# A change to a kernel

A Trainium2 kernel in raw Bass for eight cores. Each change is traced through the code before it is run; then its result is given, and at the end why.

## The inputs

From the reference program:

~~~python
D_MODEL = 1024
BATCH = 16
SEQ = 2048
DEPTH = 1
DEC_BATCH = 16
DEC_SEQ = 4096
PAST_LEN = 128
N_HEADS = 8
QK_NOPE_DIM = 64
QK_ROPE_DIM = 32
QK_DIM = QK_NOPE_DIM + QK_ROPE_DIM
V_HEAD_DIM = 64
Q_LORA_RANK = 256
KV_LORA_RANK = 128
ATTN_WIDTH = N_HEADS * V_HEAD_DIM
ROPE_THETA = 10000.0
Q_BLOCK = 128
LRU_WIDTH = D_MODEL
LRU_BLOCKS = 8
LRU_BLOCK_DIM = LRU_WIDTH // LRU_BLOCKS
CONV_WIDTH = 4
LRU_C = 8.0
N_DIRECTIONS = 2
D_FF = 2816
FFN_RESIDUAL = 0.5
N_SUBLAYERS = 3
EPS = 1e-6
SPLIT_POINTS = (
    Q_LORA_RANK,
    Q_LORA_RANK + KV_LORA_RANK,
    Q_LORA_RANK + KV_LORA_RANK + QK_ROPE_DIM,
    Q_LORA_RANK + KV_LORA_RANK + QK_ROPE_DIM + LRU_WIDTH,
    Q_LORA_RANK + KV_LORA_RANK + QK_ROPE_DIM + 2 * LRU_WIDTH,
    Q_LORA_RANK + KV_LORA_RANK + QK_ROPE_DIM + 2 * LRU_WIDTH + D_MODEL,
)
COMBINED_WIDTH = Q_LORA_RANK + KV_LORA_RANK + QK_ROPE_DIM + 2 * LRU_WIDTH + 2 * D_MODEL
kernel_name = "hybrid_mla_rglru_macaron_encoder"
def setup_inputs(seed: int = 0) -> dict:
    key = jax.random.key(seed)
    ks = jax.random.split(key, 32)
    f32 = jnp.float32
    def normal(k, shape, scale):
        return jax.random.normal(k, shape, f32) * scale
    u = jax.random.uniform(ks[24], (DEPTH, N_DIRECTIONS, LRU_WIDTH), f32, minval=0.9, maxval=0.999)
    a_base = u ** (1.0 / LRU_C)
    lru_lambda = jnp.log(a_base) - jnp.log1p(-a_base)
    return {
        "x_prompt": normal(ks[0], (BATCH, SEQ, D_MODEL), 1.0),
        "x_sample": normal(ks[1], (DEC_BATCH, DEC_SEQ, D_MODEL), 1.0),
        "c_prompt": normal(ks[2], (BATCH, D_MODEL), 1.0),
        "c_sample": normal(ks[3], (DEC_BATCH, D_MODEL), 1.0),
        "w_ada": normal(ks[4], (DEPTH, D_MODEL, N_SUBLAYERS * 3 * D_MODEL), 0.5 * D_MODEL ** -0.5),
        "b_ada": normal(ks[5], (DEPTH, N_SUBLAYERS * 3 * D_MODEL), 0.02),
        "g_pre": 1.0 + normal(ks[6], (DEPTH, N_SUBLAYERS, D_MODEL), 0.05),
        "g_post": 1.0 + normal(ks[7], (DEPTH, N_SUBLAYERS, D_MODEL), 0.05),
        "w_ffn1_gu": normal(ks[8], (DEPTH, D_MODEL, 2 * D_FF), D_MODEL ** -0.5),
        "w_ffn1_down": normal(ks[9], (DEPTH, D_FF, D_MODEL), D_FF ** -0.5),
        "w_in": normal(ks[10], (DEPTH, D_MODEL, COMBINED_WIDTH), D_MODEL ** -0.5),
        "g_q_norm": 1.0 + normal(ks[11], (DEPTH, Q_LORA_RANK), 0.05),
        "g_kv_norm": 1.0 + normal(ks[12], (DEPTH, KV_LORA_RANK), 0.05),
        "w_q_b": normal(ks[13], (DEPTH, Q_LORA_RANK, N_HEADS * QK_DIM), Q_LORA_RANK ** -0.5),
        "w_kv_b": normal(ks[14], (DEPTH, KV_LORA_RANK, N_HEADS * (QK_NOPE_DIM + V_HEAD_DIM)), KV_LORA_RANK ** -0.5),
        "w_attn_o": normal(ks[15], (DEPTH, ATTN_WIDTH, D_MODEL), ATTN_WIDTH ** -0.5),
        "conv_w": normal(ks[16], (DEPTH, CONV_WIDTH, LRU_WIDTH), CONV_WIDTH ** -0.5),
        "conv_b": normal(ks[17], (DEPTH, LRU_WIDTH), 0.02),
        "lru_w_a": normal(ks[18], (DEPTH, N_DIRECTIONS, LRU_BLOCKS, LRU_BLOCK_DIM, LRU_BLOCK_DIM), LRU_BLOCK_DIM ** -0.5),
        "lru_b_a": normal(ks[19], (DEPTH, N_DIRECTIONS, LRU_WIDTH), 0.1),
        "lru_w_i": normal(ks[20], (DEPTH, N_DIRECTIONS, LRU_BLOCKS, LRU_BLOCK_DIM, LRU_BLOCK_DIM), LRU_BLOCK_DIM ** -0.5),
        "lru_b_i": normal(ks[21], (DEPTH, N_DIRECTIONS, LRU_WIDTH), 0.1),
        "lru_lambda": lru_lambda,
        "w_lru_o": normal(ks[22], (DEPTH, LRU_WIDTH, D_MODEL), LRU_WIDTH ** -0.5),
        "w_out": normal(ks[23], (DEPTH, D_MODEL, D_MODEL), D_MODEL ** -0.5),
        "w_ffn2_gu": normal(ks[25], (DEPTH, D_MODEL, 2 * D_FF), D_MODEL ** -0.5),
        "w_ffn2_down": normal(ks[26], (DEPTH, D_FF, D_MODEL), D_FF ** -0.5),
    }
~~~

## The kernel

This version passes the check below. Parts that the changes do not touch are left out, as marked.

~~~python
import contextlib
import collections
import numpy as np
import concourse.bass as bass
import concourse.mybir as mybir
from concourse.bass_utils import run_bass_kernel_spmd
from concourse.ap import AP
F32, BF16 = mybir.dt.float32, mybir.dt.bfloat16
AF = mybir.ActivationFunctionType
ALU = mybir.AluOpType
D = 1024
T = 512
DFF = 2816
NH = 8
NOC_FF = DFF // 128
# ... lines 16 to 22 stand in the diff
                 "seq", "t_end", "t_start")
    def __init__(self, eng, fn, dma_key):
        self.eng = eng
        self.fn = fn
        self.deps = []
        self.dma_waits = []
        self.signal = False
# ... lines 30 to 36 left out
class Prog:
# ... lines 38 to 62 left out
    def add(self, eng, fn, r=(), w=(), dma_key=None):
# ... lines 64 to 66 left out
        seen = set()
# ... lines 68 to 95 left out
    def flush(self):
# ... lines 97 to 102 left out
        for op in ops:
            wd = self.waited[op.eng]
            need = {}
            for d in op.deps:
                s = self.esem[d.eng]
# ... lines 108 to 125 left out
        def emit_stream(engname, eng):
            for op in by_eng[engname]:
                for s, cnt in op.waits:
                    eng.wait_ge(s, cnt)
                ins = op.fn(eng)
                if op.dma_key is not None:
                    ins.then_inc(dsem[op.dma_key], 16)
                elif op.signal:
                    ins.then_inc(esem[op.eng], 1)
            wd = waited[engname]
            for s, cnt in finals:
                if wd.get(s.name, 0) < cnt:
                    wd[s.name] = cnt
                    eng.wait_ge(s, cnt)
# ... lines 140 to 155 left out
class Req:
    __slots__ = ("eng", "fn", "r", "w", "dur", "dma_key", "prio", "tbl", "nbytes", "ready", "co", "n")
    def __init__(self, eng, fn, r, w, dur, dma_key=None, tbl=None, nbytes=0, prio=None):
        self.eng = eng
        self.fn = fn
        self.r = list(r)
        self.w = list(w) + [k for k in self.r if isinstance(k, tuple) and k[0] == "ps" and k not in w]
        self.dur = dur
        self.dma_key = dma_key
        self.tbl = tbl
        self.nbytes = nbytes
        self.prio = prio
        self.ready = 0.0
        self.co = None
        self.n = 0
# ... lines 171 to 173 left out
        self.bufs = bufs
# ... lines 175 to 183 left out
class Sched:
# ... lines 185 to 196 left out
    def spawn(self, gen, prio, name):
        self.live += 1
        self.advance(Co(gen, prio, name), None)
    def signal(self, ev, n=1):
        c = self.events.get(ev, 0) + n
        self.events[ev] = c
        ws = self.event_wait.get(ev)
        if ws:
            go = [x for x in ws if x[1] <= c]
            self.event_wait[ev] = [x for x in ws if x[1] > c]
            for co, _ in go:
                self.advance(co, None)
# ... lines 209 to 232 left out
    def advance(self, co, value):
        while True:
# ... lines 235 to 240 left out
            if isinstance(q, Req):
# ... lines 242 to 245 left out
                pe_in = q.eng == "pe"
                for d in self.P.hazards(q.r, q.w):
                    e = d.t_end
                    if d.eng == q.eng:
# ... lines 250 to 256 stand in the diff
                    t += 0.5
                q.ready = t
# ... lines 259 to 288 left out
        bk = None
# ... lines 290 to 307 left out
    def run(self):
        P = self.P
        cache = {}
        while True:
# ... lines 312 to 318 left out
            q = bq
            self.pending[be].remove(q)
            dur = q.dur
            if be == "act" and q.tbl is not None and self.table not in self.TABLES[q.tbl]:
# ... lines 323 to 332 stand in the diff
                self.busy[be] += dur
                end = bs + dur
            op = P.add(q.eng, q.fn, q.r, q.w, q.dma_key)
            op.t_end = end
# ... lines 337 to 339 left out
        if self.live:
            for ev, ws in self.event_wait.items():
# ... lines 342 to 344 left out
def acq(pool, ticket=None, n=1):
    return ("acq", pool, ticket, n)
def need(ev, n=1):
    return ("need", ev, n)
U_UP = 8 * 256
U_DN = NOC_FF * 128
U_W = 2 * 8 * 128
U_M = 2 * 12 * 128
# ... lines 353 to 358 stand in the diff
    gu = np.stack([wg, wu], axis=3)
    gu = gu.transpose(2, 1, 0, 3, 4)
    dn = w_dn.reshape(NOC_FF, 128, 8, 128).transpose(2, 1, 0, 3)
# ... lines 362 to 375 left out
    wq = np.concatenate([wqb[..., 0:64].reshape(2, 128, 512), wqb[..., 64:80].reshape(2, 128, 128),
                         wqb[..., 80:96].reshape(2, 128, 128)], axis=-1).transpose(1, 0, 2)
    parts["wq"] = np.ascontiguousarray(wq).ravel()
    wkv = inp["w_kv_b"][0].reshape(128, NH, 128)
# ... lines 380 to 423 left out
    first = ap2[:, 0:1]
# ... lines 425 to 433 left out
def build(seq_lens, order, wsize, woffs, coltile=True):
# ... lines 435 to 437 left out
    NS = len(seq_lens)
    SMAX = max(seq_lens)
    tiles = {}
    g = 0
    for s, S in enumerate(seq_lens):
        tiles[s] = []
        for ti in range(S // T):
# ... lines 445 to 447 left out
        return nc.dram_tensor(name, list(shape), dt, kind="ExternalInput").ap()
    def dscr(name, shape, dt):
        return nc.dram_tensor(name, list(shape), dt, kind="Internal").ap()
# ... lines 451 to 472 left out
    V_d = [dscr("V%d" % s, [4, 128, S // 128, 128], BF16) for s, S in enumerate(seq_lens)]
# ... lines 474 to 482 left out
    with stack:
# ... lines 484 to 486 left out
        S_ = Sched(P)
        def sb(name, shape, dt):
            return stack.enter_context(nc.sbuf_tensor("sb_" + name, list(shape), dt))
        def mkpool(name, n, shape, dt):
# ... lines 491 to 508 stand in the diff
        l_rr = sb("l_rr", [128, 1024], F32)
        l_ii = sb("l_ii", [128, 1024], F32)
        l_a2 = sb("l_a2", [128, 1024], F32)
        l_hf = sb("l_hf", [128, 1024], F32)
        l_wg = sb("l_wg", [128, 4, 128], BF16)
        l_st = sb("l_st", [128, 2], F32)
        ones_b = sb("ones_b", [128, 128], BF16)
        twos_b = sb("twos_b", [128, 128], BF16)
        modp = sb("modp", [128, 3, 3, NS, 8], F32)
# ... lines 518 to 528 left out
        wq_s = sb("wq_s", [128, 2, 768], BF16)
        wkv_s = sb("wkv_s", [128, 1024], BF16)
# ... lines 531 to 536 left out
        def bk(i, h):
            return ("ps", 2 * i + h)
        def rel(pool, *idx):
# ... lines 540 to 545 stand in the diff
            if bias is not None:
                kw["bias"] = bias
                np_ += 1
            if scale is not None:
                kw["scale"] = scale
                if not isinstance(scale, float):
                    np_ += 1
            tbl = {AF.Exp: "exp", AF.Tanh: "tanh", AF.Ln: "ln", AF.Sqrt: "sqrt", AF.Silu: "silu"}.get(func)
            dur = 0.19 + 0.09 * np_ + n / 1200.0
            return Req("act", lambda e: e.activation(out=out, in_=in_, func=func, **kw), r, w, dur, tbl=tbl)
        def cpy(eng, out, in_, r, w, n=512, fast=1.0):
            if eng == "act":
                return act(out, in_, AF.Identity, r, w, n)
            return Req(eng, lambda e: e.tensor_copy(out=out, in_=in_), r, w, 0.17 + n / 960.0 / fast)
        def tt(eng, out, in0, in1, op, r, w, n=512, fast=1.0):
            dur = 0.17 + n / 960.0 / fast if eng == "dve" else 0.3 + n / 430.0
            return Req(eng, lambda e: e.tensor_tensor(out=out, in0=in0, in1=in1, op=op), r, w, dur)
        def ts(eng, out, in0, s1, s2, op0, op1, r, w, n=512, fast=1.0):
            dur = 0.2 + n / 960.0 / fast if eng == "dve" else 0.3 + n / 600.0
            return Req(eng, lambda e: e.tensor_scalar(out=out, in0=in0, scalar1=s1, scalar2=s2, op0=op0, op1=op1),
                       r, w, dur)
# ... lines 567 to 569 left out
        def dma(out, in_, key, r, w, nbytes, q="sp", prio=None):
            return Req(q, lambda e: e.dma_start(out=out, in_=in_), r, w, 0.0, dma_key=key, nbytes=nbytes, prio=prio)
        def memset(eng, ap, val, w):
            return Req(eng, lambda e: e.memset(ap, val), (), w, 0.3)
        def gelem(pool, i):
            return (pool.name, i)
        def setup():
# ... lines 577 to 588 left out
            yield act(lam[:], lam[:], AF.Exp, ["lam"], ["lam"], 16, scale=-1.0)
            yield act(lam[:], lam[:], AF.Ln, ["lam", "one_c"], ["lam"], 16, bias=one_c[:, 0:1])
            yield ts("dve", nsp[:], lam[:], -8.0, None, ALU.mult, ALU.bypass, ["lam"], ["nsp"], 16)
# ... lines 592 to 598 stand in the diff
        def mods():
            yield need("sc")
# ... lines 601 to 632 left out
                    wb_d[o:o + 128 * usz].rearrange("(p n) -> p n", p=128))
        def consts():
            for name, dst, n in (("wq", wq_s[:].rearrange("p a n -> p (a n)"), 1536), ("wkv", wkv_s[:], 1024)):
                src, _ = wsrc(name, 0, n)
                yield dma(dst, src, "c_" + name, (), [name], 128 * n * 4, q="pool")
        UNIT = {"up1": ("up1", U_UP), "dn1": ("dn1", U_DN), "W": ("win", U_W), "M": ("wm", U_M), "O": ("wout", U_O),
                "up2": ("up2", U_UP), "dn2": ("dn2", U_DN)}
        seen_w = set()
        def wload(sub):
            for n, (kind, u) in enumerate(sub):
                name, usz = UNIT[kind]
                wi = yield acq(WS)
# ... lines 645 to 656 left out
        wq = collections.deque()
        wcount = [0]
        def next_w():
            wcount[0] += 1
# ... lines 661 to 669 stand in the diff
            rel(PS, sl)
            yield act(rt[:], rt[:], AF.Exp, [("h", out)], [("h", out)], 512, scale=-0.5)
        def accum(acc, bi):
# ... lines 673 to 675 left out
        def n0(a, ticket):
# ... lines 677 to 695 left out
            for p in range(4):
                gi = yield acq(GP)
                gt = GP.bufs[gi]
                yield dma(two(gt[:]), x_d[g][:, 2 * p:2 * p + 2, :], ("g", gi), (), [("g", gi)], 524288)
                yield tt("dve", two(gt[:]), two(gt[:]), bc2(HP.bufs[hi][:]), ALU.mult, [("g", gi), ("h", hi)], [("g", gi)], 1024)
                for k in range(2):
                    fc = 2 * p + k
                    yield act(HT.bufs[ht][:, fc, :], gt[:, k * 512:(k + 1) * 512], AF.Identity,
                              [("g", gi), ("modp", 0, 1), ("modp", 0, 0)], [("ht", ht, fc)], 512,
                              scale=modp[:, 0, 1, s, fc:fc + 1], bias=modp[:, 0, 0, s, fc:fc + 1])
                    S_.signal(("hT0", a, "k"))
                rel(GP, gi)
            rel(HP, hi)
        hts = {}
        def n0_all(jobs):
            for a, ticket in jobs:
                yield from n0(a, ticket)
        def norm_mid(job, ft, acc, j, eps, epsk, xsrc, xkey, xdst, dkey, jn, ticket, name):
# ... lines 714 to 745 left out
            for p in range(4):
                gi = yield acq(GP)
                gt = GP.bufs[gi]
                yield tt("dve", two(gt[:]), f[:, 2 * p:2 * p + 2, :], bc2(HP.bufs[hi][:]), ALU.mult,
                         [("ft", ft, p), ("h", hi)], [("g", gi)], 1024)
                for k in range(2):
                    fc = 2 * p + k
                    yield act(HT.bufs[ht][:, fc, :], gt[:, k * 512:(k + 1) * 512], AF.Identity,
                              [("g", gi), ("modp", jn, 1), ("modp", jn, 0)], [("ht", ht, fc)], 512,
                              scale=modp[:, jn, 1, s, fc:fc + 1], bias=modp[:, jn, 0, s, fc:fc + 1])
                    S_.signal((name, job, "k"))
                rel(GP, gi)
            rel(HP, hi)
            rel(FT, ft)
        def norm_out(job, ft, acc):
            s, ti, t0, g = job
            f = FT.bufs[ft]
            hi = yield acq(HP)
# ... lines 764 to 779 left out
        PR_NORM, PR_EV, PR_ATT, PR_L, PR_MAIN, PR_BG = 0.0, 0.5, 1.0, 1.2, 2.0, 3.0
# ... lines 781 to 790 left out
        def u_up(job, kind, name):
# ... lines 792 to 795 left out
            for oc in range(NOC_FF):
                yield next_w()
                wi = wq.popleft()
# ... lines 799 to 809 stand in the diff
        def sq_evac(sl, ft, p, st):
# ... lines 811 to 823 left out
        def u_down(job, kind, ticket, done):
# ... lines 825 to 827 left out
            for p in range(4):
                sl = yield acq(PS)
                for h in range(2):
# ... lines 831 to 841 stand in the diff
        acn = [0]
        def lat(job, sl0, sl1):
            s, ti, t0, g = job
            S = seq_lens[s]
# ... lines 846 to 854 left out
            yield cpy("act", k_[0:48, :], pp[sl1][0:48, 512:1024], [bk(sl1, 1)], [("h", hkr)], 512)
            rel(PS, sl1)
            bq, bkv = yield acq(BP, None, 2)
# ... lines 858 to 866 stand in the diff
            yield act(rt[:], pp[sl][:], AF.Ln, [bk(sl, 0), bk(sl, 1), "eps"], [("g", gr)], 1024, bias=eps_t[:, 0:1],
                      scale=1.0 / 256)
            rel(PS, sl)
            yield act(rt[:], rt[:], AF.Exp, [("g", gr)], [("g", gr)], 1024, scale=-0.5)
            cqn = BP.bufs[bq]
# ... lines 872 to 879 left out
            gcs = yield acq(GP)
            cs = GP.bufs[gcs]
            yield dma(two(cs[:]), rope_d[ti], ("g", gcs), (), [("g", gcs)], 524288)
# ... lines 883 to 900 stand in the diff
            pk2 = [bk(sl, 0), bk(sl, 1)]
            yield tt("dve", two(G1[:]), two(pp[sl][:]), bc2(c_), ALU.mult, pk2 + [("g", gcs)], [("g", g1)], 1024)
            yield tt("dve", two(G2[:]), two(pp[sl][:]), bc2(s_), ALU.mult, pk2 + [("g", gcs)], [("g", g2)], 1024)
            rel(PS, sl)
            bo = yield acq(BP)
# ... lines 906 to 923 left out
            yield dma(KR_d[s][:, t0:t0 + T].rearrange("(a p) t -> p a t", a=2), two(B[0:16, :]), ("bst", bo), [("b", bo)],
                      [("KR", s, ti)], 32768)
            rel(BP, bo)
# ... lines 927 to 944 stand in the diff
                    outs.append((V_d[s][:, :, kc, :].rearrange("j p e -> p j e"), ("V", s, kc)))
                S_.spawn(lat_store(sl, outs, ("QKV", s)), PR_EV, "vst")
            rel(BP, bkv)
        def lat_store(sl, outs, ev):
            bo = yield acq(BP)
# ... lines 950 to 960 left out
        def w_evac(job, sl, kind, c):
# ... lines 962 to 992 left out
            S_.signal(ev)
        def u_W(job):
            yield need(("hTb", job))
            ht = hts.pop(("hTb", job))
            h = HT.bufs[ht]
            keep = []
            for u in range(N_W):
                yield next_w()
                wi = wq.popleft()
# ... lines 1002 to 1012 stand in the diff
                    if u == 1:
                        S_.spawn(lat(job, keep[0], keep[1]), PR_EV, "lat")
# ... lines 1015 to 1045 left out
        def u_M(job, tk_mg, tk_ft):
# ... lines 1047 to 1052 left out
            for u in range(4):
# ... lines 1054 to 1057 left out
                wi = wq.popleft()
                wv = WS.bufs[wi][:, 0:U_M].rearrange("p (a k n) -> p a k n", a=2, k=12)
# ... lines 1060 to 1072 stand in the diff
            S_.signal("otfree")
            ft = yield acq(FT, tk_ft)
            tk = tk_hT[job]
# ... lines 1076 to 1079 left out
            for p in range(4):
                yield next_w()
                wi = wq.popleft()
# ... lines 1083 to 1093 stand in the diff
        def lru():
            yield need("setup")
            for s in order:
                S = seq_lens[s]
# ... lines 1098 to 1100 left out
                for c in range(8):
                    src, _ = wsrc("wlg", c, U_LG)
                    yield dma(l_wg[:].rearrange("p a n -> p (a n)"), src, "l_wg", (), ["l_wg"], 262144 * 2, q="pool")
                    for d in range(2):
                        for bi in range(nb):
                            b = bi if d == 0 else nb - 1 - bi
                            t0 = b * 1024
                            if d == 0:
                                lo = max(t0 - 1, 0)
                                hi = min(t0 + 1026, S)
                                o = lo - (t0 - 1)
                                yield dma(l_xl[:, o:o + hi - lo], XL_d[s][:, c, lo:hi], "l_xl",
# ... lines 1113 to 1123 left out
                            else:
                                if bi > 0:
                                    yield dma(l_xc[:], XC_d[s][:, c, t0:t0 + 1024], "l_xc", [("XC", s, c, b)], ["l_xc"], 524288)
                                yield dma(l_hf[:], HF_d[s][:, c, t0:t0 + 1024], "l_hf", [("HF", s, c, b)], ["l_hf"], 524288)
                                yield dma(l_xl[:, 0:1024], GY_d[s][:, c, t0:t0 + 1024], "l_gy",
                                          [("GY", s, ti, c // 2 * 2) for ti in (2 * b, 2 * b + 1)], ["l_xl"], 262144)
# ... lines 1130 to 1138 stand in the diff
                            yield act(l_a2[:], l_rr[:], AF.Exp, ["l_rr", "nsp"], ["l_a2"], 1024,
                                      scale=nsp[:, d, c:c + 1], bias=nsp[:, d, c:c + 1])
                            yield act(l_rr[:], l_rr[:], AF.Exp, ["l_rr", "nsp2"], ["l_rr"], 1024,
                                      scale=nsp2[:, d, c:c + 1], bias=nsp2[:, d, c:c + 1])
# ... lines 1143 to 1158 left out
                            else:
                                yield tt("pool", l_a2[:], l_a2[:], l_hf[:], ALU.add, ["l_a2", "l_hf"], ["l_a2"], 1024)
                                yield stt(l_xcb[:], l_a2[:], 0.5, l_xl[:, 0:1024], ALU.mult, ALU.mult, ["l_a2", "l_xl"],
                                          ["l_xcb"], 1024)
                                g0 = tiles[s][2 * b][3]
                                yield dma(HY_d[g0:g0 + 2, :, c, :].rearrange("g p t -> p g t"), two(l_xcb[:]), "l_yst",
                                          ["l_xcb"], [("HY", s, b, c)], 262144)
                                S_.signal(("HY", s, b))
        QSCALE = 96.0 ** -0.5
        pairs = [(s, j) for s in order for j in range(4)]
        CH = 1024
        def kv_load():
            yield need("setup")
            for n, (s, j) in enumerate(pairs):
                S = seq_lens[s]
                yield need(("QKV", s), 8 * (S // T))
                for ch in range(SMAX // CH):
                    if n > 0:
                        yield need(("kfree", n - 1, ch))
                    if ch < S // CH:
# ... lines 1179 to 1182 left out
                        for hl in range(2):
                            yield dma(Kp[64:96, hl, c0:c0 + CH], KR_d[s][:, c0:c0 + CH], ("kld", ch),
                                      [("KR", s, ti) for ti in tis], [("K", ch, hl)], 65536)
                        S_.signal(("kld", n, ch))
# ... lines 1187 to 1194 stand in the diff
            for n, (s, j) in enumerate(pairs):
                S = seq_lens[s]
# ... lines 1197 to 1215 left out
        def att_qk():
            nq = 0
            nn = 0
            for n, (s, j) in enumerate(pairs):
                S = seq_lens[s]
                nkc = S // 128
                tl = tiles[s]
                for (_, ti, t0, g) in tl:
                    nq += 1
                    yield need("qld", nq)
                    qi = qq.popleft()
                    qb = QB.bufs[qi]
                    for kc in range(nkc):
                        ch = kc // 8
                        if ti == 0 and kc % 8 == 0:
# ... lines 1231 to 1240 stand in the diff
                            S_.signal(("kfree", n, ch))
# ... lines 1242 to 1270 stand in the diff
                S = seq_lens[s]
                nkc = S // 128
                tl = tiles[s]
# ... lines 1274 to 1299 stand in the diff
        jobs = []
        for k in range(len(o) + 1):
# ... lines 1302 to 1312 left out
        units = []
        pend = None
        for kind, t in jobs:
# ... lines 1316 to 1324 left out
            else:
                units.append(("M", t))
                if pend is not None:
                    units.append(pend)
                units.append(("up2", t))
                pend = ("dn2", t)
        units.append(pend)
        sub = []
        tk_h = 0
        tk_f = 0
        tk_hT, tk_hTb, tk_hy, tk_mg, tk_ft = {}, {}, {}, {}, {}
        n0_jobs, m_jobs = [], []
        for kind, t in units:
# ... lines 1338 to 1341 left out
            elif kind == "up2":
                sub += [("up2", u) for u in range(NOC_FF)]
                tk_hT[t] = tk_h
                tk_h += 1
            elif kind == "W":
                sub += [("W", u) for u in range(N_W)]
                tk_hTb[t] = tk_h
                tk_h += 1
            elif kind == "M":
                sub += [("M", u) for u in range(4)] + [("O", u) for u in range(4)]
                m_jobs.append((t, tk_h))
# ... lines 1353 to 1434 left out
~~~

## The check

Each version is built for the chip and then run in the instruction-level simulator with its race detector on. The run must end, and the outputs must be finite and agree with the reference within bounds. A version can fail by a data race, a semaphore race, a deadlock, NaN or inf, wrong values, a read of memory that it has not written, or a refusal by the build. The simulator fills memory that was never written with NaN and refuses most reads of bytes that still belong to an earlier tile. The race detector takes semaphore waits and drains, with what follows from them, as order. Queue order serves between TensorE's matmuls and transposes, except in the row-tile case below; on another engine it does not order a compute instruction's write after an earlier compute instruction's read, whatever the distance. It also counts as data races, when nothing orders them, two engines on one PSUM bank and 32-partition quadrant, reads included; two matmuls from different row tiles of one tiling mode into one bank and quadrant; and two Pool instructions in which different Q7 cores both read or both write the same 16 partitions, the cores being counted from each operand's start partition. A wait on an engine's compute instruction covers its earlier compute instructions. Most reads of SBUF or PSUM bytes last written under another tensor's name are refused, padding included.

## Change 1, to the kernel above

~~~diff
--- before.py
+++ after.py
@@ -16,7 +16,7 @@
 EPS = 1e-6
 N_CORES = 8
 BIG = 1e18
-T_MM = 0.24
+T_MM = 0.225
 T_SEM = 0.15
 class _Op:
     __slots__ = ("eng", "fn", "deps", "dma_waits", "signal", "count", "dma_key", "dma_count", "waits",
@@ -250,7 +250,7 @@
                         if pe_in:
                             continue
                     elif d.dma_key is None:
-                        e += T_SEM + (0.35 if pe_in else 0.0)
+                        e += T_SEM + (0.3 if pe_in else 0.0) + (0.25 if d.eng == "pe" else 0.0)
                     if e > t:
                         t = e
                 if q.eng == "sp" and t > 0:
@@ -323,10 +323,10 @@
                 self.table = self.TABLES[q.tbl][0]
                 dur += 1.3
             if q.dma_key is not None:
-                issue = 0.07 if be == "sp" else 0.6
+                issue = 0.36 if be == "sp" else 0.9
                 self.eng_free[be] = bs + issue
-                self.dma_free = max(self.dma_free, bs) + q.nbytes / 200e3
-                end = max(self.dma_free, bs + 2.0) + (0.5 if be == "sp" else 1.5)
+                self.dma_free = max(self.dma_free, bs) + q.nbytes / 205e3
+                end = max(self.dma_free + 1.7, bs + 2.5) + (0.0 if be == "sp" else 1.5)
                 self.busy[be] += issue
             else:
                 self.eng_free[be] = bs + dur
@@ -353,6 +353,7 @@
 U_O = 2 * 8 * 128
 U_LG = 4 * 128
 N_W = 18
+N_HP, N_BP, N_PT, N_GP, N_WS = 4, 6, 3, 4, 4
 def _ffn_layout(w_gu, w_dn):
     wg = w_gu[:, :DFF].reshape(8, 128, NOC_FF, 128)
     wu = w_gu[:, DFF:].reshape(8, 128, NOC_FF, 128)
@@ -491,18 +492,19 @@
             return Pool(name, [sb("%s%d" % (name, i), shape, dt) for i in range(n)])
         pp = [stack.enter_context(nc.psum_tensor("pp%d" % i, [128, 1024], F32)) for i in range(4)]
         PS = Pool("ps", pp)
-        WS = mkpool("ws", 4, [128, U_M], BF16)
+        WS = mkpool("ws", N_WS, [128, U_M], BF16)
         HT = mkpool("ht", 2, [128, 8, T], BF16)
         FT = mkpool("ft", 2, [128, 8, T], F32)
         AC = mkpool("ac", 1, [128, NOC_FF, T], BF16)
-        GP = mkpool("g", 4, [128, 1024], F32)
-        HP = mkpool("h", 5, [128, 512], F32)
-        BP = mkpool("b", 6, [128, 1024], BF16)
-        PT = mkpool("pt", 4, [128, 1024], BF16)
+        GP = mkpool("g", N_GP, [128, 1024], F32)
+        HP = mkpool("h", N_HP, [128, 512], F32)
+        BP = mkpool("b", N_BP, [128, 1024], BF16)
+        PT = mkpool("pt", N_PT, [128, 1024], BF16)
         QB = mkpool("q", 2, [128, 2, T], BF16)
         OTb = sb("otb", [128, 4, T], BF16)
-        Kp = sb("Kp", [128, 2, SMAX], BF16)
-        Vp = sb("Vp", [128, SMAX // 128, 128], BF16)
+        KV = sb("KV", [128, 2 * SMAX + SMAX // 128 * 192], BF16)
+        Kp = KV[:, 0:2 * SMAX].rearrange("p (h t) -> p h t", h=2)
+        Vp = KV[:, 2 * SMAX:2 * SMAX + SMAX // 128 * 192].rearrange("p (k e) -> p k e", e=192)
         l_xl = sb("l_xl", [128, 1028], BF16)
         l_xc = sb("l_xc", [128, 1024], F32)
         l_xcb = sb("l_xcb", [128, 1024], BF16)
@@ -540,6 +542,22 @@
             S_.release(pool, *idx)
         def mm(out, lhsT, rhs, start, stop, r, w, dur=T_MM):
             return Req("pe", lambda e: e.matmul(out, lhsT, rhs, start=start, stop=stop), r, w, dur)
+        def mmg(items, r, w, dur=None):
+            def fn(e):
+                ins = None
+                for out, lhsT, rhs, start, stop in items:
+                    ins = e.matmul(out, lhsT, rhs, start=start, stop=stop)
+                return ins
+            return Req("pe", fn, r, w, T_MM * len(items) if dur is None else dur)
+        def chain(out, wv, rv, n, r, w, step=4, first=None):
+            k = 0
+            while k < n:
+                m = 1 if first is not None else min(step, n - k)
+                if first is not None:
+                    yield first(k)
+                yield mmg([(out, wv(i), rv(i), i == 0, i == n - 1) for i in range(k, k + m)],
+                          [x for i in range(k, k + m) for x in r(i)], w)
+                k += m
         def act(out, in_, func, r, w, n=512, bias=None, scale=None):
             kw = {}
             np_ = 0
@@ -592,7 +610,8 @@
             yield ts("dve", nsp2[:], lam[:], -4.0, None, ALU.mult, ALU.bypass, ["lam"], ["nsp2"], 16)
             lf = lrubh[:].rearrange("p a b c -> p (a b c)")
             yield ts("dve", lf, lf, 0.5, None, ALU.mult, ALU.bypass, ["lrubh"], ["lrubh"], 32)
-            yield memset("pool", Kp[96:128, :, :].rearrange("p h t -> p (h t)"), 0.0, ["kpad"])
+            yield memset("pool", KV[96:128, 0:2 * SMAX], 0.0, ["kpad"])
+            yield memset("pool", Vp[:, :, 64:128], 1.0, ["vones"])
             for i in range(2):
                 yield memset("pool", QB.bufs[i][96:128, :, :].rearrange("p h t -> p (h t)"), 0.0, [("qpad", i)])
             S_.signal("setup")
@@ -661,9 +680,8 @@
             return need("w", wcount[0])
         def rstd(acc, width, dim, eps, epsk, out):
             sl = yield acq(PS)
-            for h in range(width):
-                yield mm(pp[sl][:, 0:512], ones_b[:, :], BP.bufs[acc][:, h * 512:(h + 1) * 512], h == 0, h == width - 1,
-                         [("b", acc), "ones"], [bk(sl, 0)])
+            yield mmg([(pp[sl][:, 0:512], ones_b[:, :], BP.bufs[acc][:, h * 512:(h + 1) * 512], h == 0, h == width - 1)
+                       for h in range(width)], [("b", acc), "ones"], [bk(sl, 0)])
             rel(BP, acc)
             rt = HP.bufs[out]
             yield act(rt[:], pp[sl][:, 0:512], AF.Ln, [bk(sl, 0), epsk], [("h", out)], 512, bias=eps[:, 0:1], scale=1.0 / dim)
@@ -799,11 +817,9 @@
                 wv = WS.bufs[wi][:, 0:U_UP].rearrange("p (k n) -> p k n", k=8)
                 sl = yield acq(PS)
                 for hf in range(2):
-                    for kc in range(8):
-                        if oc == 0 and hf == 0:
-                            yield need((name, job, "k"), kc + 1)
-                        yield mm(pp[sl][:, hf * 512:(hf + 1) * 512], wv[:, kc, hf * 128:(hf + 1) * 128], h[:, kc, :],
-                                 kc == 0, kc == 7, [("ws", wi), ("ht", ht, kc)], [bk(sl, hf)])
+                    yield from chain(pp[sl][:, hf * 512:(hf + 1) * 512], lambda k: wv[:, k, hf * 128:(hf + 1) * 128],
+                                     lambda k: h[:, k, :], 8, lambda k: [("ws", wi), ("ht", ht, k)], [bk(sl, hf)],
+                                     first=(lambda k: need((name, job, "k"), k + 1)) if oc == 0 and hf == 0 else None)
                 rel(WS, wi)
                 S_.spawn(up_evac(sl, oc), PR_EV, "upev")
             rel(HT, ht)
@@ -831,11 +847,9 @@
                     yield next_w()
                     wi = wq.popleft()
                     wv = WS.bufs[wi][:, 0:U_DN].rearrange("p (k n) -> p k n", k=NOC_FF)
-                    for kc in range(NOC_FF):
-                        if p == 0 and h == 0:
-                            yield need(("ac", kc), acn[0])
-                        yield mm(pp[sl][:, h * 512:(h + 1) * 512], wv[:, kc, :], AC.bufs[0][:, kc, :], kc == 0,
-                                 kc == NOC_FF - 1, [("ws", wi), ("ac", kc)], [bk(sl, h)])
+                    yield from chain(pp[sl][:, h * 512:(h + 1) * 512], lambda k: wv[:, k, :], lambda k: AC.bufs[0][:, k, :],
+                                     NOC_FF, lambda k: [("ws", wi), ("ac", k)], [bk(sl, h)],
+                                     first=(lambda k: need(("ac", k), acn[0])) if p == 0 and h == 0 else None)
                     rel(WS, wi)
                 S_.spawn(sq_evac(sl, ft, p, st), PR_EV, "dnev")
             rel(AC, 0)
@@ -858,9 +872,8 @@
             yield act(BP.bufs[bq][:], cqt[:], AF.Square, [("g", gcq)], [("b", bq)], 1024)
             yield act(BP.bufs[bkv][:, 0:512], ckv[:], AF.Square, [("h", hkv)], [("b", bkv)], 512)
             sl = yield acq(PS)
-            for h in range(2):
-                yield mm(pp[sl][:, 0:512], ones_b[:, :], BP.bufs[bq][:, h * 512:(h + 1) * 512], h == 0, h == 1,
-                         [("b", bq), "ones"], [bk(sl, 0)])
+            yield mmg([(pp[sl][:, 0:512], ones_b[:, :], BP.bufs[bq][:, h * 512:(h + 1) * 512], h == 0, h == 1)
+                       for h in range(2)], [("b", bq), "ones"], [bk(sl, 0)])
             yield mm(pp[sl][:, 512:1024], twos_b[:, :], BP.bufs[bkv][:, 0:512], True, True, [("b", bkv), "twos"], [bk(sl, 1)])
             gr = yield acq(GP)
             rt = GP.bufs[gr]
@@ -883,18 +896,15 @@
             c_, s_ = cs[:, 0:512], cs[:, 512:1024]
             for q2 in range(2):
                 sl = yield acq(PS)
-                for h in range(2):
-                    j = 2 * q2 + h
-                    for kc in range(2):
-                        yield mm(pp[sl][:, h * 512:(h + 1) * 512], wq_s[:, kc, j * 128:(j + 1) * 128],
-                                 cqn[:, kc * 512:(kc + 1) * 512], kc == 0, kc == 1, ["wq", ("b", bq)], [bk(sl, h)])
+                yield mmg([(pp[sl][:, h * 512:(h + 1) * 512], wq_s[:, kc, (2 * q2 + h) * 128:(2 * q2 + h + 1) * 128],
+                            cqn[:, kc * 512:(kc + 1) * 512], kc == 0, kc == 1) for h in range(2) for kc in range(2)],
+                          ["wq", ("b", bq)], [bk(sl, 0), bk(sl, 1)])
                 S_.spawn(lat_store(sl, [(QN_d[g, 2 * q2:2 * q2 + 2].rearrange("j p t -> p j t"), ("QN", g, q2))], ("QKV", s)),
                          PR_EV, "qst")
             sl = yield acq(PS)
-            for h in range(2):
-                for kc in range(2):
-                    yield mm(pp[sl][:, h * 512:(h + 1) * 512], wq_s[:, kc, 512 + h * 128:640 + h * 128],
-                             cqn[:, kc * 512:(kc + 1) * 512], kc == 0, kc == 1, ["wq", ("b", bq)], [bk(sl, h)])
+            yield mmg([(pp[sl][:, h * 512:(h + 1) * 512], wq_s[:, kc, 512 + h * 128:640 + h * 128],
+                        cqn[:, kc * 512:(kc + 1) * 512], kc == 0, kc == 1) for h in range(2) for kc in range(2)],
+                      ["wq", ("b", bq)], [bk(sl, 0), bk(sl, 1)])
             rel(BP, bq)
             g1, g2 = yield acq(GP, None, 2)
             G1, G2 = GP.bufs[g1], GP.bufs[g2]
@@ -927,18 +937,14 @@
             S_.signal(("QKV", s))
             for q2 in range(2):
                 sl = yield acq(PS)
-                for h in range(2):
-                    j = 2 * q2 + h
-                    yield mm(pp[sl][:, h * 512:(h + 1) * 512], wkv_s[:, j * 128:(j + 1) * 128], ckn[:, 0:512], True, True,
-                             ["wkv", ("b", bkv)], [bk(sl, h)])
+                yield mmg([(pp[sl][:, h * 512:(h + 1) * 512], wkv_s[:, (2 * q2 + h) * 128:(2 * q2 + h + 1) * 128],
+                            ckn[:, 0:512], True, True) for h in range(2)], ["wkv", ("b", bkv)], [bk(sl, 0), bk(sl, 1)])
                 S_.spawn(lat_store(sl, [(KN_d[s][2 * q2:2 * q2 + 2, :, t0:t0 + T].rearrange("j p t -> p j t"),
                                          ("KN", s, ti, q2))], ("QKV", s)), PR_EV, "kst")
             for q2 in range(2):
                 sl = yield acq(PS)
-                for h in range(2):
-                    a = 2 * q2 + h
-                    yield mm(pp[sl][:, h * 512:(h + 1) * 512], ckn[:, a * 128:(a + 1) * 128], wkv_s[:, 512:1024], True, True,
-                             ["wkv", ("b", bkv)], [bk(sl, h)])
+                yield mmg([(pp[sl][:, h * 512:(h + 1) * 512], ckn[:, (2 * q2 + h) * 128:(2 * q2 + h + 1) * 128],
+                            wkv_s[:, 512:1024], True, True) for h in range(2)], ["wkv", ("b", bkv)], [bk(sl, 0), bk(sl, 1)])
                 outs = []
                 for h in range(2):
                     kc = ti * 4 + 2 * q2 + h
@@ -1002,11 +1008,9 @@
                 wv = WS.bufs[wi][:, 0:U_W].rearrange("p (a k n) -> p a k n", a=2, k=8)
                 sl = yield acq(PS)
                 for a in range(2):
-                    for kc in range(8):
-                        if u == 0 and a == 0:
-                            yield need(("hTb", job, "k"), kc + 1)
-                        yield mm(pp[sl][:, a * 512:(a + 1) * 512], wv[:, a, kc, :], h[:, kc, :], kc == 0, kc == 7,
-                                 [("ws", wi), ("ht", ht, kc)], [bk(sl, a)])
+                    yield from chain(pp[sl][:, a * 512:(a + 1) * 512], lambda k: wv[:, a, k, :], lambda k: h[:, k, :], 8,
+                                     lambda k: [("ws", wi), ("ht", ht, k)], [bk(sl, a)],
+                                     first=(lambda k: need(("hTb", job, "k"), k + 1)) if u == 0 and a == 0 else None)
                 rel(WS, wi)
                 if u < 2:
                     keep.append(sl)
@@ -1060,13 +1064,10 @@
                 for a in range(2):
                     oc = 2 * u + a
                     sl = yield acq(PS)
-                    for kc in range(12):
-                        if kc < 4:
-                            yield mm(pp[sl][:, 0:512], wv[:, a, kc, :], OTb[:, kc, :], kc == 0, kc == 3,
-                                     [("ws", wi), "otb"], [bk(sl, 0)])
-                        else:
-                            yield mm(pp[sl][:, 512:1024], wv[:, a, kc, :], hy[:, kc - 4, :], kc == 4, kc == 11,
-                                     [("ws", wi), ("ht", ht, kc - 4)], [bk(sl, 1)])
+                    yield from chain(pp[sl][:, 0:512], lambda k: wv[:, a, k, :], lambda k: OTb[:, k, :], 4,
+                                     lambda k: [("ws", wi), "otb"], [bk(sl, 0)])
+                    yield from chain(pp[sl][:, 512:1024], lambda k: wv[:, a, k + 4, :], lambda k: hy[:, k, :], 8,
+                                     lambda k: [("ws", wi), ("ht", ht, k)], [bk(sl, 1)])
                     S_.spawn(m_evac(job, sl, oc, mg, ba, bl), PR_EV, "mev")
                 rel(WS, wi)
             rel(HT, ht)
@@ -1083,11 +1084,9 @@
                 wv = WS.bufs[wi][:, 0:U_O].rearrange("p (a k n) -> p a k n", a=2, k=8)
                 sl = yield acq(PS)
                 for a in range(2):
-                    for kc in range(8):
-                        if p == 0 and a == 0:
-                            yield need(("mg", job, kc))
-                        yield mm(pp[sl][:, a * 512:(a + 1) * 512], wv[:, a, kc, :], HT.bufs[mg][:, kc, :], kc == 0, kc == 7,
-                                 [("ws", wi), ("ht", mg, kc)], [bk(sl, a)])
+                    yield from chain(pp[sl][:, a * 512:(a + 1) * 512], lambda k: wv[:, a, k, :],
+                                     lambda k: HT.bufs[mg][:, k, :], 8, lambda k: [("ws", wi), ("ht", mg, k)], [bk(sl, a)],
+                                     first=(lambda k: need(("mg", job, k))) if p == 0 and a == 0 else None)
                 rel(WS, wi)
                 S_.spawn(sq_evac(sl, ft, p, st), PR_EV, "oev")
             rel(HT, mg)
@@ -1130,9 +1129,9 @@
                             yield cpy("dve", l_xcb[:], l_xc[:], ["l_xc"], ["l_xcb"], 1024, fast=2.0)
                             for gi, buf, bkey in ((0, l_rr, "l_rr"), (1, l_ii, "l_ii")):
                                 sl = yield acq(PS)
-                                for h in range(2):
-                                    yield mm(pp[sl][:, h * 512:(h + 1) * 512], l_wg[:, 2 * d + gi, :],
-                                             l_xcb[:, h * 512:(h + 1) * 512], True, True, ["l_wg", "l_xcb"], [bk(sl, h)])
+                                yield mmg([(pp[sl][:, h * 512:(h + 1) * 512], l_wg[:, 2 * d + gi, :],
+                                            l_xcb[:, h * 512:(h + 1) * 512], True, True) for h in range(2)],
+                                          ["l_wg", "l_xcb"], [bk(sl, 0), bk(sl, 1)])
                                 yield act(buf[:], pp[sl][:], AF.Tanh, [bk(sl, 0), bk(sl, 1), "lrubh"], [bkey], 1024,
                                           scale=0.5, bias=lrubh[:, d, gi, c:c + 1])
                                 rel(PS, sl)
@@ -1187,8 +1186,10 @@
                     if n > 0:
                         yield need(("vfree", n - 1, ch))
                     if ch < S // CH:
-                        yield dma(Vp[:, ch * 8:(ch + 1) * 8, :], V_d[s][j, :, ch * 8:(ch + 1) * 8, :], ("vld", ch),
-                                  [("V", s, kc) for kc in range(ch * 8, ch * 8 + 8)], [("Vk", ch)], 262144)
+                        for hl in range(2):
+                            yield dma(Vp[:, ch * 8:(ch + 1) * 8, 128 * hl:128 * hl + 64],
+                                      V_d[s][j, :, ch * 8:(ch + 1) * 8, 64 * hl:64 * hl + 64], ("vld", ch),
+                                      [("V", s, kc) for kc in range(ch * 8, ch * 8 + 8)], [("Vk", ch, hl)], 262144)
                         S_.signal(("vld", n, ch))
         def q_load():
             yield need("setup")
@@ -1231,10 +1232,10 @@
                             yield need(("kld", n, ch))
                         yield need("pslack", nn - 3)
                         sl = yield acq(PS)
-                        for hl in range(2):
-                            yield mm(pp[sl][:, hl * 512:(hl + 1) * 512], Kp[:, hl, kc * 128:(kc + 1) * 128], qb[:, hl, :],
-                                     True, True, [("K", ch), ("K", ch, 0), ("K", ch, 1), "kpad", ("qpad", qi)] +
-                                     [("q", qi, x) for x in range(3)], [bk(sl, hl)])
+                        yield mmg([(pp[sl][:, hl * 512:(hl + 1) * 512], Kp[:, hl, kc * 128:(kc + 1) * 128], qb[:, hl, :],
+                                    True, True) for hl in range(2)],
+                                  [("K", ch), ("K", ch, 0), ("K", ch, 1), "kpad", ("qpad", qi)] +
+                                  [("q", qi, x) for x in range(3)], [bk(sl, 0), bk(sl, 1)])
                         S_.spawn(att_exp(sl, nn), PR_ATT, "exp")
                         nn += 1
                         if ti == len(tl) - 1 and kc % 8 == 7:
@@ -1242,29 +1243,24 @@
                     rel(QB, qi)
                 for ch in range(S // CH, SMAX // CH):
                     S_.signal(("kfree", n, ch))
-        def att_sum(os, n, nkc, idx, pa, pb):
-            yield tt("dve", PT.bufs[pb][:], PT.bufs[pa][:], PT.bufs[pb][:], ALU.add, [("pt", pa), ("pt", pb)], [("pt", pb)],
-                     1024, fast=2.0)
-            rel(PT, pa)
-            yield need(("ones", n), idx)
-            for hl in range(2):
-                yield mm(pp[os][64 * hl:64 * hl + 64, 512:1024], ones_b[:, 64 * hl:64 * hl + 64],
-                         PT.bufs[pb][:, hl * 512:(hl + 1) * 512], idx == 0, idx == nkc // 2 - 1,
-                         ["ones", ("pt", pb)], [bk(os, 1)], 0.12)
-            rel(PT, pb)
-            S_.signal(("ones", n))
-        def att_fin(os, s, j, g, n, nkc):
-            yield need(("ones", n), nkc // 2)
-            hi = yield acq(HP)
-            rc = HP.bufs[hi]
-            yield Req("dve", lambda e: e.reciprocal(out=rc[:], in_=pp[os][:, 512:1024]), [bk(os, 1)], [("h", hi)], 3.4)
+        def att_fin(os, s, j, g):
+            h1, h2 = yield acq(HP, None, 2)
+            t, rc = HP.bufs[h1], HP.bufs[h2]
+            pa, pb = pp[os][:, 0:512], pp[os][:, 512:1024]
+            yield cpy("act", rc[0:64, :], pa[64:128, :], [bk(os, 0)], [("h", h2)], 512)
+            yield cpy("act", rc[64:128, :], pb[0:64, :], [bk(os, 1)], [("h", h2)], 512)
+            yield cpy("dve", t[0:64, :], pa[0:64, :], [bk(os, 0)], [("h", h1)], 512)
+            yield cpy("dve", t[64:128, :], pb[64:128, :], [bk(os, 1)], [("h", h1)], 512)
+            rel(PS, os)
+            yield Req("dve", lambda e: e.reciprocal(out=rc[:], in_=rc[:]), [("h", h2)], [("h", h2)], 3.4)
             bo = yield acq(BP)
-            yield tt("dve", BP.bufs[bo][:, 0:512], pp[os][:, 0:512], rc[:], ALU.mult, [bk(os, 0), ("h", hi)], [("b", bo)])
-            rel(PS, os)
-            rel(HP, hi)
+            yield tt("dve", BP.bufs[bo][:, 0:512], t[:], rc[:], ALU.mult, [("h", h1), ("h", h2)], [("b", bo)])
+            rel(HP, h1, h2)
             yield dma(OT_d[g][:, j, :], BP.bufs[bo][:, 0:512], ("bst", bo), [("b", bo)], [("OT", g, j)], 131072)
             rel(BP, bo)
             S_.signal(("OT", g))
+        def vw(kc, hl):
+            return Vp[:, kc, 64 * hl:64 * hl + 128]
         def att_pv():
             nn = 0
             for n, (s, j) in enumerate(pairs):
@@ -1274,26 +1270,21 @@
                 for (_, ti, t0, g) in tl:
                     yield need(("P", nn))
                     os = yield acq(PS)
-                    prev = None
                     for kc in range(nkc):
                         ch = kc // 8
                         if ti == 0 and kc % 8 == 0:
                             yield need(("vld", n, ch))
                         yield need(("P", nn))
                         pi = pq.pop(nn)
-                        for hl in range(2):
-                            yield mm(pp[os][64 * hl:64 * hl + 64, 0:512], Vp[:, kc, 64 * hl:64 * hl + 64],
-                                     PT.bufs[pi][:, hl * 512:(hl + 1) * 512], kc == 0, kc == nkc - 1,
-                                     [("Vk", ch), ("pt", pi)], [bk(os, 0)], 0.12)
+                        yield mmg([(pp[os][:, hl * 512:(hl + 1) * 512], vw(kc, hl), PT.bufs[pi][:, hl * 512:(hl + 1) * 512],
+                                    kc == 0, kc == nkc - 1) for hl in range(2)], [("Vk", ch, 0), ("Vk", ch, 1), ("pt", pi), "vones"],
+                                  [bk(os, 0), bk(os, 1)])
+                        rel(PT, pi)
                         nn += 1
                         S_.signal("pslack")
-                        if kc % 2 == 0:
-                            prev = pi
-                        else:
-                            S_.spawn(att_sum(os, (n, ti), nkc, kc // 2, prev, pi), PR_ATT, "asum")
                         if ti == len(tl) - 1 and kc % 8 == 7:
                             S_.signal(("vfree", n, ch))
-                    S_.spawn(att_fin(os, s, j, g, (n, ti), nkc), PR_ATT, "afin")
+                    S_.spawn(att_fin(os, s, j, g), PR_ATT, "afin")
                 for ch in range(S // CH, SMAX // CH):
                     S_.signal(("vfree", n, ch))
         o = list(order)
~~~

### Trace

1. Hunks in order.
- `T_MM`, `T_SEM` terms, DMA `issue`/`end`: cost model only; they change the order of ops.
- `N_HP, N_BP, N_PT, N_GP, N_WS = 4, 6, 3, 4, 4`: HP 5→4, PT 4→3.
- `KV`: `Kp` and a 192-wide `Vp` in one tensor.
- `mmg`, `chain`: several matmuls in one `Req`.
- `setup`: `kpad` memset on `KV`; new `vones` memset.
- `rstd`, `u_up`, `u_down`, `lat` (five), `u_W`, `u_M` (two), `lru`: `mm` loops become `mmg`/`chain`.
- `kv_load`: two V DMAs per chunk, keys `("Vk", ch, hl)`, semaphore `("vld", ch)`.
- `att_qk`: `mmg` over both banks.
- `att_sum` removed; `att_fin` rewritten; `vw`.
- `att_pv`: 128-column weights, both banks of `os`, immediate `rel(PT, pi)`.

2. SBUF per partition, SMAX = 4096. Old `Kp` + `Vp`: 16384 + 32·128·2 = 24576 B. `KV`: (8192 + 6144)·2 = 28672 B, +4096. One HP buffer less: −2048; one PT buffer less: −2048. Net 0.

3. Does a grouped request lose a completion signal? `fn` returns the last `ins`; `emit_stream` emits the waits, calls `op.fn(eng)`, then `ins.then_inc(esem[op.eng], 1)`. The Trainium skill, "TensorE: Matmul & The Clock Gate", states that matmuls start and end in program order, so one increment on the last is sound. All use K = 128 from partition 0, so one row tile. Each `mmg` that spans both halves lists `bk(sl, 0), bk(sl, 1)`.

4. `chain` closures: do `hf`, `a`, `wv`, `wi` bind late? The item list and `r(i)` are evaluated as lists when `mmg` is called, under `yield from`, inside the loop trip that defines them; `fn` holds the finished `items`. n = 22, step 4: groups 0-3, 4-7, …, 16-19, then `min(4, 2)` gives 20-21; start at i = 0, stop at i = 21. With `first`, m = 1 and each `need` precedes its matmul as before. In `u_M`, `wv[:, a, k + 4, :]` against `hy[:, k, :]` for k = 0..7 reproduces kc = 4..11, flags included.

5. `Vp` layout: per kc, columns 0:64 = V head 0 (DMA hl = 0, source 0:64), 64:128 = ones, 128:192 = V head 1 (DMA hl = 1, source 64:128). `vw(kc, 0)` = 0:128 = [V0 | 1]; `vw(kc, 1)` = 64:192 = [1 | V1]. For kc = 31 the slice ends at 8192 + 31·192 + 192 = 14336, the tensor's end. Every byte read is written under `KV`: ones by the memset over all 32 chunks, V by the DMAs. The memset is one Pool instruction over 128 partitions from partition 0.

6. PV accumulation: bank 0 gets O0 on partitions 0-63 and the head-0 sums on 64-127; bank 1 gets the head-1 sums on 0-63 and O1 on 64-127. Each bank has one group, start at kc = 0, stop at nkc − 1 (15 or 31); the start flag of bank 1 clears only bank 1's bits. The sum now covers every kc directly, which replaces `att_sum`.

7. `att_fin` values: `rc[0:64]` ← `pa[64:128]` (sum 0), `rc[64:128]` ← `pb[0:64]` (sum 1), `t[0:64]` = O0, `t[64:128]` = O1; the product has the old layout. The two ACT copies shift the start partition by 64. They have one input, both starts are multiples of 32, and the output is fp32 SBUF; the equal-start check applies to two SBUF inputs of DVE ops, and the `tt` reads `t[:]`, `rc[:]` both from partition 0. On a limit for 64-partition shifts on ScalarE the Trainium skill does not say. The in-place `reciprocal` has identical input and output patterns.

8. PSUM collisions in `att_fin`: ACT reads bank 0 on quadrants 2-3, DVE reads bank 0 on quadrants 0-1; bank 1 the other way round. Quadrants differ, and `self.w = list(w) + [k for k in self.r if ... k[0] == "ps" ...]` turns each read into a write of the bank key, so the four copies are ordered per bank anyway. After `rel(PS, os)` the next matmul on that bank depends on the DVE copy, which itself waited on the ACT copy. The removed `need(("ones", n), ...)` is replaced by position: `att_fin` is spawned after the last PV request is added, so the key dependence on `bk(os, ·)` exists.

9. Same-engine neighbours: two ACT writes to `("h", h2)` and two DVE writes to `("h", h1)` touch disjoint partitions; `reciprocal` then `tt` is a DVE read after write on `("h", h2)`, declared in both. How `hazards` treats same-engine pairs is left out.

10. Pool neighbours in `setup`: `KV[96:128, ...]`, then `Vp[:, :, 64:128]`, then `QB.bufs[0][96:128]`, with keys `kpad`, `vones`, `qpad` and no dependence among them. Counted from each start partition, the first writes partitions 96-127 with cores 0-1, the second with cores 6-7. Is that the Pool race of the check? The bytes are disjoint: elements 0:8192 against 8192 onward. "GPSIMD Engine Reference" in the Trainium skill places the hazard on data one core writes and another core reads in the next instruction; no byte is shared here. A count by partitions alone within one tensor would flag the pair, so this stays a residual risk.

11. V loads: two DMAs share `("vld", ch)`, values 16 and 32 on pair 0. Can a wait be met by the wrong increment? The only reader lists both `("Vk", ch, 0), ("Vk", ch, 1)` and is issued after `S_.signal(("vld", n, ch))`, which follows both DMAs, so the larger count, 32, covers both. The wait merging is left out. On reload (n = 1, after `("vfree", 0, ch)`) each DMA writes a key read by PV requests and depends on PE, plus a write-after-write on the earlier DMA: hl = 0 may wait for a count on the shared semaphore, but the PV matmul it also follows had waited for 32. The strided destination misses columns 64:128, so `vones` survives. Descriptors: 128·8 runs of 128 B per DMA, 64 per engine.

12. Pool depth. PT = 3: no pairing remains, each buffer is released after its PV request, and `pslack` (nn − 3) is signalled there; a fourth exp blocks on `acq` only until a PV goes, and `att_pv` acquires `os` after `need(("P", nn))`. HP = 4: `att_fin` takes two while holding `os`, and releases `os` before `acq(BP)`. `lat` holds two HP and then needs PS and two BP; `rstd` holds one HP and needs PS. With `lat` (2) and a norm (1) holding HP, `att_fin` waits with one slot; three PS slots remain, held by main chains whose evacuations are partly left out. A stall would need all of those to want HP; the printed lines show no such cycle.

13. Weighing: no fault is certain. The possible ones, by order met: a scheduler stall on HP = 4 or refusal of the shifted ACT copy at build, then the Pool memset pair. The riskiest new access is the `vones` memset beside `kpad` in `KV`, closed by `Vp = KV[:, 2 * SMAX:...]` starting past the padded range. The forecast is a pass.

Verdict before the run: it passes the check (chance of passing: 66 in 100).

### Result

The version failed with a data race.

~~~text
RaceCondition: Serialization hazard (Pool instruction with Q7 core 0 writing SBUF partitions 96-111 then Pool instruction with Q7 core 6 writing SBUF partitions 96-111): the earlier instruction is Pool instruction #9 and engine Pool is only synchronized with Pool instructions through #4 when the current instruction issues; two Q7 cores both reading, or both writing, the same 16 SBUF partitions at the same time can corrupt data and hang the Pool engine (seen on trn2 hardware). Make the Pool engine wait for the earlier instruction's completion before it issues the current one.
Earlier instruction:
I-90499 :  PL Memset out=[dt.bfloat16@sb_KV_set+1376256:[[14336, 32], [1, 8192]]] mode=Const constant=0 
Current instruction:
I-90500 :  PL Memset out=[dt.bfloat16@sb_KV_set+8256:[[14336, 128], [192, 32], [1, 64]]] mode=Const constant=16256  update:S[s_pool]++1
~~~

## Trying a fix

Step 10 found this pair: I-90499, Pool #9, is its `kpad` memset (core 0 on partitions 96-111); I-90500 is `vones` (core 6 there). Pool had waited only through #4. The two `qpad` memsets repeat core 0; one engine without Q7 cores removes every pairing.

~~~diff
--- before.py
+++ after.py
@@ -611,8 +611,8 @@
             lf = lrubh[:].rearrange("p a b c -> p (a b c)")
             yield ts("dve", lf, lf, 0.5, None, ALU.mult, ALU.bypass, ["lrubh"], ["lrubh"], 32)
-            yield memset("pool", KV[96:128, 0:2 * SMAX], 0.0, ["kpad"])
-            yield memset("pool", Vp[:, :, 64:128], 1.0, ["vones"])
+            yield memset("dve", KV[96:128, 0:2 * SMAX], 0.0, ["kpad"])
+            yield memset("dve", Vp[:, :, 64:128], 1.0, ["vones"])
             for i in range(2):
-                yield memset("pool", QB.bufs[i][96:128, :, :].rearrange("p h t -> p (h t)"), 0.0, [("qpad", i)])
+                yield memset("dve", QB.bufs[i][96:128, :, :].rearrange("p h t -> p (h t)"), 0.0, [("qpad", i)])
             S_.signal("setup")
         def mods():
~~~

VectorE has no Q7 cores, so the four setup memsets no longer meet each other or a later 128-partition Pool instruction on partitions 96-127. Their keys still make the matmuls wait, now on VectorE; bytes and space are unchanged. The order of requests moves a little. Faults hidden so far could show: the interleaved V loads beside `vones`, or `att_fin` with its shifted copies. A pass remains the likelier end. Chance of passing: 74 in 100.

The patched version passed the check.

The run confirms that the version passes once the four memsets are on VectorE; it was not run on a chip. The patch cures the fault. It removes the pairings of these four memsets. The rest of the change stays. That the keys make the matmuls wait for the memsets rests on the body of `hazards` and on parts of `add`, which are left out; the pass agrees with it.

## Why change 1 failed

The deciding rule stands in the check's description: two Pool instructions in which different Q7 cores both write the same 16 partitions race when nothing orders them, cores counted from each operand's start partition, whether or not bytes are shared. Before the change the `kpad` and `qpad` memsets all started at partition 96, so each group stayed with one core.

The message reports corruption and hangs seen on trn2.

The trace in hindsight. Step 10 had the pair and its cores, then leaned on "The bytes are disjoint" and "no byte is shared here", which left only a residual risk. It tested against the skill page rather than the check's wording, which names partitions only. "Within one tensor" was also an invented limit; the following `qpad` memset likely pairs with `vones` too (not run).

Step 13 repeated the error ("closed by `Vp = KV[:, 2 * SMAX:...]`") although it named this access the riskiest. The two faults that it listed first, by order met, did not occur: the patched version keeps `N_HP` = 4 and the shifted ACT copies, and it passed.

To carry over. When a Pool instruction is added beside others with no wait or explicit drain between them, compare start partitions and map cores to 16-partition groups: two cores writing, or reading, one group is a race even on disjoint bytes.
